# Transformer-like block: two modulated gated feed-forwards around a recurrent mixing layer

A Trainium2 kernel in Tile, and a series of changes to it. Each change is traced through the code, then its result is given.

The kernel keeps 1056 tokens in three column chunks and runs a gated feed-forward, a mixing layer and a second gated feed-forward, with most fp32 matmul operands split into a high and a low float32r half. Weights stream through two tags of `wpool`: five `raw` slots filled by DMA and eight `wh` slots that hold the split halves, consumed by `w_get` in the fixed order `self.order`. Weight tiles in `FAST` use a seven-product block scheme on the combinations `T1` to `T4`, where `T2` overwrites the block `B12`. Side work such as `ada_rest`, `combs` and `ln` is written as generators that `poll` steps when the estimated TensorE time `self.pe` passes their due time. Tile derives the semaphores and slot waits, while TensorE keeps program order through `manual_schedule`, as do VectorE, ScalarE and GpSimd during startup and `ffn_first`.

## The inputs

The reference program's inputs, by name, type and shape:

~~~text
x_prompt: float32 [1, 1024, 1024]
x_sample: float32 [1, 32, 1024]
c_prompt: float32 [1, 1024]
c_sample: float32 [1, 1024]
state_conv: float32 [1, 1, 3, 512]
state_lru: float32 [1, 1, 512]
ln_in_g: float32 [1024]
ln_in_b: float32 [1024]
w_ada: float32 [1, 1024, 9216]
b_ada: float32 [1, 9216]
ln_g: float32 [1, 3, 1024]
ln_b: float32 [1, 3, 1024]
ffn1_w1: float32 [1, 1024, 2816]
ffn1_w3: float32 [1, 1024, 2816]
ffn1_w2: float32 [1, 2816, 1024]
ffn2_w1: float32 [1, 1024, 2816]
ffn2_w3: float32 [1, 1024, 2816]
ffn2_w2: float32 [1, 2816, 1024]
w_in: float32 [1, 1024, 2048]
w_out: float32 [1, 1024, 1024]
conv_w: float32 [1, 4, 512]
conv_b: float32 [1, 512]
lru_wa: float32 [1, 8, 64, 64]
lru_ba: float32 [1, 512]
lru_wx: float32 [1, 8, 64, 64]
lru_bx: float32 [1, 512]
lru_lambda: float32 [1, 512]
sg_ln_g: float32 [1, 512]
sg_ln_b: float32 [1, 512]
sg_w: float32 [1, 4, 128, 128]
sg_b: float32 [1, 4, 128]
~~~

## The kernel

This version passes the check below. Parts that the changes do not touch are left out, as marked.

~~~python
import math
from contextlib import ExitStack
import numpy as np
import concourse.bacc as bacc
import concourse.bass as bass
import concourse.tile as tile
from concourse import mybir
from concourse.bass_utils import run_bass_kernel_spmd
from concourse.masks import make_identity
F32 = mybir.dt.float32
F32R = mybir.dt.float32r
AF = mybir.ActivationFunctionType
ALU = mybir.AluOpType
PSUM = bass.MemoryType.PSUM
DRAM = bass.MemoryType.DRAM
P = 128
D = 1024
K = 8
T = 1056
NP = 1024
NS = 32
FF = 22
ALPHA = float(2.0 ** 0.25)
EPS = 1e-5
CH = [(0, 384), (384, 384), (768, 288)]
PIECES = [(0, 0, 384), (1, 0, 384), (2, 0, 288)]
SEG = [[(0, 384, 0)], [(0, 384, 0)], [(0, 256, 0), (256, 32, 1)]]
_COLS = [("c", 16), ("lnin_g", 8), ("lnin_b", 8), ("b_ada", 72), ("ln_g", 24), ("ln_b", 24),
         ("conv_w", 16), ("conv_b", 4), ("ba", 4), ("bx", 4), ("lam", 4), ("h0", 4),
         ("hist", 12), ("sg_g", 4), ("sg_b", 4)]
COL = {}
# ... lines 32 to 35 left out
NV = _o
BLOCKS = [[0, 1, 2]] + [[b, b + 1] for b in range(3, 19, 2)] + [[19, 20, 21]]
FAST = {1: range(3, FF), 2: range(3, FF)}
PARTS = ["A11", "S2", "A12", "S1", "S3", "A22", "S4", "A21"]
RING, RAWS = 8, 5
STEPS = {
# ... lines 42 to 50 left out
def segs(pc):
    c, a, n = pc
    t = CH[c][0] + a
    p = min(n, NP - t)
    return [(0, p, 0)] + ([(p, n - p, 1)] if n > p else [])
def f_halves(n, block):
    return [(f"f{n}w2", t, h) for h in range(2) for t in block]
def h_halves(n, t):
    if t in FAST[n]:
        return [(f"f{n}", t, p) for p in PARTS]
    return [(f"f{n}w{q}", t, h) for q in (1, 3) for h in range(2)]
def stream_order():
# ... lines 63 to 72 left out
    return s
def raws_of(e):
    nm, t, h = e
    return [(nm, t)] if h in (0, 1) else [(f"{nm}w1", t), (f"{nm}w3", t)]
def raw_order():
    o = []
    for e in stream_order():
        o += [r for r in raws_of(e) if r not in o]
    return o
class Tot:
    pass
class Core:
# ... lines 85 to 97 left out
    def pool(self, name, side=None, **kw):
        es = ExitStack()
        p = es.enter_context(self.tc.tile_pool(name=name, bufs=1, side=side, reuse_waits="tile", **kw))
        return p, es
    def ps(self, name="ps"):
        return self.psum.tile([P, 512], F32, tag="ps", name=name, bufs=8)
    def mm(self, out, a, b, start, stop, passes=1):
        self.nc.tensor.matmul(out, a, b, start=start, stop=stop, skip_group_check=True)
        self.pe += max(out.free_size() / 2.4, 53.0) * passes / 1000.0
    def go(self, gen, kind=None):
        e = [self.pe, gen, kind]
        self.side.append(e)
        return e
    def poll(self):
        for e in list(self.side):
            while e in self.side and e[0] <= self.pe:
                self._step(e)
    def _step(self, e):
        try:
            e[0] = max(e[0], self.pe) + next(e[1])
        except StopIteration:
            self.side.remove(e)
    def drain(self, e, out=False):
        if e[2] is not None:
            for x in [x for x in self.side if x[2] is not None and x[2][0] == e[2][0] and x[2] < e[2]]:
                self.drain(x, True)
        while e in self.side and not (out and self.ln_out.get(e[2])):
            self._step(e)
# ... lines 126 to 141 left out
    def w_raw(self):
        n = self.n_raw
        if n >= len(self.raw_list):
            return
        r = self.wpool.tile([P, 1024], F32, tag="raw", name="raw", bufs=RAWS)
        self.nc.sync.dma_start(r, self.i["wst"][n])
        self.raws[self.raw_list[n]] = r
        self.n_raw += 1
    def split(self, dst_h, dst_l, src, e=None):
        self.nc.scalar.activation(dst_h, src, AF.Copy)
        (e or self.nc.vector).tensor_tensor(dst_l, src, dst_h.bitcast(F32), ALU.subtract)
    def w_tile(self, e):
        home = self.home(e)
        if home is None:
            return self.wpool.tile([P, 2, 512], F32R, tag="wh", name="wh", bufs=RING)
        pool = getattr(self, home[0])
        if home[1] == "wx":
            return pool.tile([P, 2, 512], F32R, tag="wx", name="wx", bufs=2)
# ... lines 160 to 163 left out
    def _tx(self, pool, n):
        t = pool.tile([P, n, 2, 512], F32R, tag="tx", name="wt3", bufs=2)
        return [t[:, i] for i in range(n)]
    def w_source(self, e):
        nm, t, h = e
        if h in (0, 1):
            return self.raws[nm, t][:, h * 512:(h + 1) * 512]
        r = [self.raws[f"{nm}w{q}", t].rearrange("p (a c) -> p a c", a=2) for q in (1, 3)]
        a = {f"A{i + 1}{j + 1}": r[i][:, j] for i in range(2) for j in range(2)}
        G = self.nc.gpsimd
        if h == "S2":
            x = self.wpool.tile([P, 1024], F32, tag="raw", name="wsum", bufs=RAWS)
            self.sums[nm, t] = x
            G.tensor_tensor(x[:, 0:512], a["A21"], a["A22"], ALU.add)
            G.tensor_tensor(x[:, 512:1024], x[:, 0:512], a["A11"], ALU.subtract)
        if h == "S3":
            G.tensor_tensor(a["A11"], a["A11"], a["A21"], ALU.subtract)
        if h == "S4":
            G.tensor_tensor(a["A12"], a["A12"], self.sums[nm, t][:, 512:1024], ALU.subtract)
        x = self.sums.get((nm, t))
        return {"S1": lambda: x[:, 0:512], "S2": lambda: x[:, 512:1024], "S3": lambda: a["A11"],
                "S4": lambda: a["A12"]}.get(h, lambda: a[h])()
    def w_split(self, e=None):
        n = self.n_split
        if n >= len(self.order):
            return
        it = self.order[n]
        e = e or (self.nc.gpsimd if self.window or str(it[2])[0] == "S" else None)
        while not all(r in self.raws for r in raws_of(it)):
            self.w_raw()
        w = self.w_tile(it)
        self.split(w[:, 0, :], w[:, 1, :], self.w_source(it), e)
        self.ws[n] = w
        self.n_split += 1
    def w_get(self, what):
        if len(what) == 2:
            return [self.w_get((*what, h)) for h in range(2)]
        n = self.n_get
        assert self.order[n] == what, (self.order[n], what)
        while self.n_split <= n:
            self.w_split()
        self.n_get += 1
        return self.ws.pop(n)
    def w_rel(self, k=2):
        self.n_rel += k
        while self.n_split < len(self.order):
            it = self.order[self.n_split]
            if sum(self.ring[self.n_rel:self.n_split + 1]) > RING:
                break
            if not self.ring[self.n_split] and (it[0], it[1] in BLOCKS[-1]) not in self.open:
                break
            self.w_split()
        n = self.n_split
        need = {r for e in self.order[:n + 4] for r in raws_of(e)}
        open_ = {r for e in self.order[n:n + 16] for r in raws_of(e)} & set(self.raws)
        room = RAWS - self.ada_live - len(open_) - any(
            e[2] == "S4" and (e[0], e[1]) in self.sums for e in self.order[n:n + 8])
        while room > 0 and self.n_raw < len(self.raw_list) and self.raw_list[self.n_raw] in need:
            self.w_raw()
            room -= 1
    def run(self):
        tc, nc = self.tc, self.nc
        self.const, es0 = self.pool("const")
        self.wpool, es1 = self.pool("wp")
        self.psum, es2 = self.pool("psum", space=PSUM)
        self.psum_close = es2
        es_d = ExitStack()
        self.dram = es_d.enter_context(tc.tile_pool(name="dram", bufs=1, space=DRAM))
        c = self.const
        self.vec = c.tile([P, NV], F32, name="vec")
        self.idn = c.tile([P, P], F32, name="idn")
        self.ones = c.tile([P, P], F32, name="ones")
        self.one_r = c.tile([P, 2, 2], F32R, name="one_r")
        self.half = c.tile([P, 4], F32, name="half")
        self.eps = c.tile([P, 1], F32, name="eps")
        self.mod = c.tile([P, 9, K, 2], F32, name="mod")
        self.AB = c.tile([P, 3, 2, K, 2], F32, name="AB")
        self.A, self.B = self.AB[:, :, 0], self.AB[:, :, 1]
        self.aG = c.tile([P, 3, K], F32, name="aG")
        self.aB = c.tile([P, 3, K], F32, name="aB")
        self.gt = c.tile([P, 3, K, 2], F32, name="gt")
        self.c4 = c.tile([P, K, 4], F32R, name="c4")
        self.cs = c.tile([P, K, 2], F32, name="cs")
        self.st = c.tile([P, 4, 8], F32, name="st")
        self.sp2 = c.tile([P, 4], F32, name="sp2")
        self.sp4 = c.tile([P, 4], F32, name="sp4")
        self.hb = c.tile([P, 8], F32, name="hb")
        self.xh = [c.tile([P, K, n], F32R, name=f"xh{i}") for i, (_, n) in enumerate(CH)]
        self.xl = [c.tile([P, K, n], F32R, name=f"xl{i}") for i, (_, n) in enumerate(CH)]
        self.w_init()
        nc.sync.dma_start(self.vec, self.i["vec"])
        make_identity(nc, self.idn)
        nc.gpsimd.memset(self.ones, 1.0)
        nc.gpsimd.memset(self.half, -0.5)
        nc.gpsimd.memset(self.eps, EPS)
        for v in range(2):
            nc.vector.tensor_copy(self.one_r[:, v, v:v + 1], self.ones[:, 0:1])
            nc.vector.tensor_scalar(self.one_r[:, v, 1 - v:2 - v], self.ones[:, 0:1], 0.0, None, ALU.mult)
        self.apool, es_a = self.pool("a1", side="left")
        self.xacc = [self.apool.tile([P, K, n], F32, name=f"xa{i}") for i, (_, n) in enumerate(CH)]
        E = mybir.EngineType
        with tc.manual_schedule(engines={E.DVE, E.Activation, E.Pool}):
            self.startup()
            gp, es_g = self.pool("g1", side="right")
            self.gpool = gp
            self.ffn_first(1)
        self.b12_free = False
        self.go(self.residual_first())
        bg = self.go(self.ada_rest())
        self.ffn(1, self.go(self.combs()), bg)
        self.drain(bg)
        self.ada_live = False
        with tc.issue_after(self.late.ins):
            self.softplus()
        ln1 = self.last_f(1)
        es_g.close()
        mixr, es_mr = self.pool("mixr", side="right")
        self.mixr = mixr
        self.open.add(("xa", False))
        self.mix(ln1, es_a, es_mr)
        ln2 = self.ln2
        gp, es_g = self.pool("g2", side="right")
        self.gpool = gp
        self.n_s = 6
        self.open.add(("f2w1", False))
        self.ffn_second(ln2)
        self.ffn(2, self.side_combs)
        ln3 = self.last_f(2)
        for e in ln3:
            self.drain(e)
        es_g.close()
        self.es_a2.close()
        es_d.close()
# ... lines 297 to 299 left out
    def v(self, name, a=None, b=None):
        o, e = COL[name]
        if a is None:
            return self.vec[:, o:e]
        return self.vec[:, o + a:o + (a + 1 if b is None else b)]
    def startup(self):
        nc, V, S = self.nc, self.nc.vector, self.nc.scalar
        sp, es = self.pool("start", side="right")
        self.ada_hl = []
# ... lines 309 to 311 left out
        for i in range(9):
            if i < 8:
                t = sp.tile([P, D], F32, name=f"xt{i}")
# ... lines 315 to 317 left out
            else:
                t = self.apool.tile([P, 4, 384], F32, tag="t4", name="xt8", bufs=2).rearrange("p a b -> p (a b)")[:, 0:D]
                nc.sync.dma_start(t[:NS], self.i["x"][NP:T])
            xt.append(t)
        self.nat = 4
        self.ada_nat = []
        for f in range(self.nat):
            w = [self.wpool.tile([P, 1024], F32, tag="wh", name="wnat", bufs=RING) for _ in range(2)]
            for j in range(2):
                nc.sync.dma_start(w[j], self.i["ada0"][2 * f + j].rearrange("p k c -> p (k c)"))
            self.ada_nat.append(w)
            if f == min(1, self.nat - 1):
                self.w_raw()
# ... lines 331 to 337 left out
        mv = sp.tile([P, 9, 2], F32, name="mv")
        rs = sp.tile([P, 9, 2], F32, name="rs")
        def stats(i):
            n = P if i < 8 else NS
            bs = sp.tile([P, 2, 6], F32, tag="bs", name="bs", bufs=2)
# ... lines 343 to 346 left out
        def norm(i):
            n = P if i < 8 else NS
            if i in (5, 8):
                V.tensor_scalar(xt[i][:n], xt[i][:n], mv[:n, i, 0:1], rs[:n, i, 0:1], ALU.subtract, ALU.mult)
                return
            V.scalar_tensor_tensor(rs[:n, i, 1:2], mv[:n, i, 0:1], -1.0, rs[:n, i, 0:1], ALU.mult, ALU.mult)
            S.activation(xt[i][:n], xt[i][:n], AF.Identity, scale=rs[:n, i, 0:1], bias=rs[:n, i, 1:2])
# ... lines 354 to 361 left out
        def out(i, dve):
            c, j = divmod(i, 3)
            m = P if i < 8 else NS
            for h in range(2):
                d = self.xacc[c][:, 4 * h:4 * h + 4, j * P:j * P + m]
                r = banks[i][h].rearrange("p (k t) -> p k t", k=4)[:, :, :m]
                if dve:
                    V.tensor_copy(d, r)
                else:
                    S.activation(d, r, AF.Copy)
# ... lines 372 to 376 left out
                norm(i - 1)
                turn(i - 1)
            if i == 9:
                self.ada_mm(0)
            if i > 1:
                out(i - 2, i > 7)
        for h in range(2):
            self.w_split()
        es.close()
    def ada_raw(self, n):
        while len(self.ada_rw) < n:
            r = self.wpool.tile([P, 1024], F32, tag="raw", name="raw", bufs=RAWS)
            self.nc.sync.dma_start(r, self.i["ada0"][len(self.ada_rw)])
            self.ada_rw.append(r)
    def ada_load(self, dve):
        nc = self.nc
# ... lines 393 to 395 left out
        if f == 6:
            w = [self.wpool.tile([P, 1024], F32R, tag="wh", name="adw", bufs=RING) for _ in range(2)]
        else:
            w = self.gpool.tile([P, 2, D], F32R, tag=("tx", "g")[m], name="adx", bufs=2)
            w = [w[:, 0], w[:, 1]]
        nc.scalar.activation(w[0], r, AF.Copy)
        self.ada_hl.append(w)
        self.n_ada += 1
        def low():
            e = nc.vector if dve else nc.gpsimd
            e.tensor_tensor(w[1], r, w[0].bitcast(F32), ALU.subtract)
        return low
    def ada_mm(self, f):
        ps = self.ps("psa")
        self.rows[f] = ps
        if f < self.nat:
            for k in range(K):
                w = self.ada_nat[f][k // 4][:, k % 4 * 2 * P:(k % 4 + 1) * 2 * P]
                self.mm(ps[0:2, 0:2 * P], self.cs[:, k, :], w, k == 0, k == K - 1, passes=4)
        else:
            for m in range(2):
                w = self.ada_hl[2 * f + m]
                o = slice(m * P, (m + 1) * P)
                for k in range(K):
                    self.mm(ps[0:4, o], self.c4[:, k, :], w[0][:, k * P:(k + 1) * P], k == 0, False)
                for k in range(K):
                    self.mm(ps[0:2, o], self.c4[:, k, 0:2], w[1][:, k * P:(k + 1) * P], False, k == K - 1)
    def ada_row(self, f):
        ps = self.rows[f]
        row = self.apool.tile([4, 2 * P], F32, tag="tot", name="arow", bufs=self.ntot)
        r = 2 if f < self.nat else 4
        self.nc.vector.tensor_copy(row[:r], ps[0:r, 0:2 * P])
        self.rows[f] = row
    def coef(self, s, g, b, sc, sh, f0, f1):
        V = self.nc.vector
# ... lines 431 to 436 left out
    def resid_coef(self, s, g, b):
        V = self.nc.vector
        V.tensor_scalar(self.aG[:, s, :], g, ALPHA, None, ALU.mult)
        V.tensor_scalar(self.aB[:, s, :], b, ALPHA, None, ALU.mult)
    def scale_x(self, s, c, k0, nk, tmp):
        X = self.xacc[c]
        for j in range(nk):
            k = k0 + j
            for (a, w, v) in SEG[c]:
                self.nc.scalar.activation(tmp[:, j, a:a + w], X[:, k, a:a + w], AF.Identity,
                                          scale=self.A[:, s, k, v:v + 1], bias=self.B[:, s, k, v:v + 1])
    def split_x(self, c, k0, nk, tmp, act=False):
        V = self.nc.vector
# ... lines 450 to 455 left out
    def modulate(self, s, c, k0, nk, tmp):
        self.scale_x(s, c, k0, nk, tmp)
        self.split_x(c, k0, nk, tmp, act=True)
    def residual(self, s, c, k):
        X = self.xacc[c]
        return self.nc.scalar.activation(X[:, k, :], X[:, k, :], AF.Identity,
                                         scale=self.aG[:, s, k:k + 1], bias=self.aB[:, s, k:k + 1])
    def rsqrt(self, out, var, scale=1.0):
        n, w = out.shape
        self.nc.vector.tensor_scalar(out, var, scale, EPS, ALU.mult, ALU.add)
        self.nc.gpsimd.tensor_tensor(out, out, self.half[:n, :w], ALU.pow)
    def h_mm(self, ps, w, c, k, first, last):
        n = CH[c][1]
# ... lines 469 to 474 left out
    def ffn_first(self, nf):
        nc, V = self.nc, self.nc.vector
        b_ada = self.v("b_ada").rearrange("p (m k) -> p m k", m=9)
        gb = self.vec[:, COL["lnin_g"][0]:COL["lnin_b"][1]].rearrange("p (a k) -> p a k", a=2)
# ... lines 479 to 492 left out
        def mod_a(f):
            t = self.apool.tile([P, 4, 384], F32, tag="t4", name="t4", bufs=2)
            for c in range(3):
                self.scale_x(0, c, f, 1, t[:, c:c + 1, :CH[c][1]])
            return t
        def mod_b(f, t):
            for c in range(3):
                self.split_x(c, f, 1, t[:, c:c + 1, :CH[c][1]], act=f >= 7)
        def mms(k):
            for q in range(2):
                for c in range(3):
                    self.h_mm(pss[q][c], w[q], c, k, k == 0, k == K - 1)
        w = pss = None
        lows = []
        self.ada_row(0)
        for f in range(K):
            ada_t(f, self.rows.pop(f))
            t = mod_a(f)
            for low in lows:
                low()
            lows.clear()
            if f + 1 < K:
                self.ada_mm(f + 1)
                self.ada_row(f + 1)
            if f == 0:
                w = [self.w_get((f"f{nf}w1", 0))]
                self.w_split(nc.gpsimd)
                self.w_split(nc.gpsimd)
                w.append(self.w_get((f"f{nf}w3", 0)))
                pss = [[self.ps() for _ in range(3)] for _ in range(2)]
            mod_b(f, t)
            for d in (False, True):
                if self.n_ada < 16:
                    lows.append(self.ada_load(d))
            if f == 1:
                self.resid_coef(0, self.v("lnin_g"), self.v("lnin_b"))
            if f >= 5:
                while self.n_raw < 6:
                    self.w_raw()
            if f >= 6:
                self.w_split(nc.gpsimd)
                self.w_split(nc.gpsimd)
            if f:
                mms(f - 1)
# ... lines 537 to 540 left out
        for c in range(3):
            self.glu(g0, c, pss[0][c], pss[1][c])
    def residual_first(self):
        yield 8.0
        for k in range(K):
            for c in range(3):
                i = self.residual(0, c, k)
                self.tc.keep_in_program_order(i)
            yield 3.0
    def glu(self, g, c, p1, p3):
        s = self.silu(c, p1)
        self.glu_end(g, c, s, p3[:, :CH[c][1]])
    def new_s(self):
        return self.gpool.tile([P, 384], F32, tag="s", name="s", bufs=self.n_s)
    def silu(self, c, x):
        n = CH[c][1]
        s = self.new_s()[:, :n]
        self.nc.scalar.activation(s, x[:, :n], AF.Silu)
        return s
    def glu_end(self, g, c, s, x):
        c0, n = CH[c]
        self.nc.vector.tensor_tensor(s, s, x, ALU.mult)
        self.split(g[0][:, c0:c0 + n], g[1][:, c0:c0 + n], s)
    def new_g(self, tag="g"):
        if tag == "t4":
            return [self.apool.tile([P, T], F32R, tag="t4", name="gt", bufs=2) for _ in range(2)]
        g = self.gpool.tile([P, 2, T], F32R, tag=tag, name="g", bufs=2)
        return [g[:, 0], g[:, 1]]
    def ada_rest(self):
        nc, V = self.nc, self.nc.vector
        b_ada = self.v("b_ada").rearrange("p (m k) -> p m k", m=9)
        raws = {}
        def raw(n):
            if n < 56 and n not in raws:
                r = self.wpool.tile([P, 2, 512], F32, tag="raw", name="raw", bufs=RAWS)
                nc.sync.dma_start(r, self.i["ada1"][n])
                raws[n] = r
        raw(0)
        yield 1.0
        for m in (2, 3, 4, 5, 6, 7, 8):
            for h in range(2):
                acc = self.gpool.tile([P, 2, 512], F32, tag="acc", name="acc", bufs=1)
                for q in range(4):
                    n = ((m - 2) * 2 + h) * 4 + q
                    raw(n)
                    raw(n + 1)
                    r = raws.pop(n)
                    for kk in range(2):
                        k = 2 * q + kk
                        for v in range(2):
                            if k == 0:
                                V.tensor_scalar(acc[:, v, :], r[:, kk, :], self.cs[:, k, v:v + 1], None, ALU.mult)
                            else:
                                V.scalar_tensor_tensor(acc[:, v, :], r[:, kk, :], self.cs[:, k, v:v + 1],
                                                       acc[:, v, :], ALU.mult, ALU.add)
                    yield 2.5 if m == 2 else 7.0
                yield 5.0 if m == 2 else 9.0
                ps = self.ps("psm")
                for v in range(2):
                    t = [self.apool.tile([P, 512], F32R, tag="tot", name="acchl", bufs=self.ntot) for _ in range(2)]
                    self.split(t[0], t[1], acc[:, v, :])
                    for q in range(2):
                        self.mm(ps[0:2, :], self.one_r[:, v, :], t[q], v + q == 0, v + q == 2)
                    if v == 0:
                        yield 3.0
                d = self.dram.tile([2, 512], F32, name=f"mrow{m}_{h}")
                for q in range(2):
                    row = self.new_s()[0:2, 0:256]
                    nc.scalar.activation(row, ps[0:2, q * 256:(q + 1) * 256], AF.Copy)
                    nc.gpsimd.dma_start(d[:, q * 256:(q + 1) * 256], row)
                with nc.allow_non_contiguous_dma(reason="a kilobyte of modulation, turned"):
                    for v in range(2):
                        nc.gpsimd.dma_start(self.mod[:, m, 4 * h:4 * h + 4, v], d[v].rearrange("(f p) -> p f", p=P))
                mod = self.mod[:, m, 4 * h:4 * h + 4, :]
                self.late = V.tensor_tensor(mod, mod, b_ada[:, m, 4 * h:4 * h + 4].unsqueeze(2).to_broadcast([P, 4, 2]), ALU.add)
            self.mods.add(m)
            if m % 3 == 2:
                s = m // 3
                f = 0.5 if s != 1 else 1.0
                V.tensor_scalar(self.gt[:, s, :, :], self.mod[:, m, :, :], f, f, ALU.mult, ALU.add)
            if m % 3 == 1:
                s = m // 3
                self.coef(s, self.v("ln_g", (s - 1) * 8, s * 8), self.v("ln_b", (s - 1) * 8, s * 8), m, m - 1, 0, K)
                self.resid_coef(s, self.v("ln_g", (s - 1) * 8, s * 8), self.v("ln_b", (s - 1) * 8, s * 8))
    def H(self, nf, t):
        half = t in self.gs
        ss = self.halves if half else []
        for q in range(half, 2):
            w = self.w_get((f"f{nf}w{(1, 3)[q]}", t))
            ps = [self.ps() for _ in range(3)]
            for k in range(K):
# ... lines 632 to 640 left out
    def g_tag(self, t):
        return "t4" if t == BLOCKS[0][2] else "tx" if t == BLOCKS[-1][2] else "g"
    def p_mm(self, ps, w, x, first, last):
        xh, xl = x
        n = xh.shape[2]
        for k in range(4):
            wh, wl = w[:, 0, k * P:(k + 1) * P], w[:, 1, k * P:(k + 1) * P]
            self.mm(ps[:, :n], wh, xh[:, k, :], first and k == 0, False)
            self.mm(ps[:, :n], wh, xl[:, k, :], False, False)
            self.mm(ps[:, :n], wl, xh[:, k, :], False, last and k == 3)
            self.poll()
    def block(self, i, c):
        return self.xh[c][:, 4 * i:4 * i + 4, :], self.xl[c][:, 4 * i:4 * i + 4, :]
    def comb(self, dst, op, x, y, k, e):
        t, u = self.new_s(), self.new_s()
        for r, i in ((t, 0), (u, 1)):
            e.tensor_tensor(r, x[i][:, k, :].bitcast(F32), y[i][:, k, :].bitcast(F32), op)
        e.tensor_tensor(t, t, u, ALU.add)
        self.split(dst[0][:, k, :], dst[1][:, k, :], t)
    def tx_tile(self):
        t = self.gpool.tile([P, 2, 4, 384], F32R, tag="tx", name="tx", bufs=2)
        return t[:, 0], t[:, 1]
    def combs(self):
        V = self.nc.vector
        B11, B12, B22 = self.block(0, 0), self.block(0, 1), self.block(1, 1)
        yield 2.0
        self.T1 = self.tx_tile()
        for k in range(4):
            self.comb(self.T1, ALU.subtract, B12, B11, k, V)
            yield 2.5
        self.T3 = self.tx_tile()
        for k in range(4):
            self.comb(self.T3, ALU.subtract, B22, B12, k, V)
            yield 2.5
        while not self.b12_free:
            yield 1.0
        self.T2 = B12
        for k in range(4):
            self.comb(self.T2, ALU.add, self.T3, B11, k, V)
            yield 3.0
    def comb_last(self):
        self.T4 = [self.apool.tile([P, 4, 384], F32R, tag="t4", name="T4", bufs=2) for _ in range(2)]
        for k in range(4):
            self.comb(self.T4, ALU.subtract, self.block(1, 0), self.T2, k, self.nc.vector)
    def H_fast(self, nf, t, later=False):
        V, S = self.nc.vector, self.nc.scalar
        n = CH[0][1]
        get = lambda p: self.w_get((f"f{nf}", t, p))
        pa, pb, pc, pf = (self.ps() for _ in range(4))
        sides = [None, None]
        def third(q, i, w):
            if not later:
                if i == 0:
                    sides[q] = self.ps()
                self.p_mm(sides[q], w, self.block(i, 2), i == 0, i == 1)
        def add(out, x, ps):
            V.tensor_tensor(out, x, ps[:, :n], ALU.add)
        B11, B21, B22 = self.block(0, 0), self.block(1, 0), self.block(1, 1)
        a11 = get("A11")
        self.p_mm(pa, a11, B11, True, False)
        s1 = self.new_s()
        S.activation(s1, pa[:, :n], AF.Copy)
# ... lines 703 to 716 left out
        w = get("S1")
        self.p_mm(pc, w, self.T1, True, False)
        self.w_rel(1)
        w = get("S3")
        self.p_mm(pb, w, self.T3, False, True)
        add(s1, s1, pb)
        u4 = self.new_s()
# ... lines 724 to 729 left out
        self.glu_end(g, 0, sa, s1)
        w = get("S4")
        self.p_mm(pc, w, B22, False, True)
        add(u2, u2, pc)
        S.activation(u2, u2, AF.Silu)
# ... lines 735 to 737 left out
        def rest():
            third(1, 0, a21)
            third(1, 1, a22)
            self.glu_end(g, 2, sd, sides[1][:, :CH[2][1]])
# ... lines 742 to 755 left out
    def H_chunks(self, nf, ts, before, half):
        gs, ws = [], []
        self.halves = []
        for t in ts:
            self.gs[t] = self.new_g()
        for c in range(3):
            self.drain(before[c], True)
            if c == 2:
                self.side_combs = self.go(self.combs())
            for j, t in enumerate(ts + [half]):
                pq = []
                for q in range(2 if t != half else 1):
                    if c == 0:
                        ws.append(self.w_get((f"f{nf}w{(1, 3)[q]}", t)))
                    ps = self.ps()
                    for k in range(K):
                        self.h_mm(ps, ws[2 * j + q], c, k, k == 0, k == K - 1)
                    pq.append(ps)
                    if c == 2:
                        self.w_rel()
                if t == half:
                    self.halves.append(self.silu(c, pq[0]))
                else:
                    self.glu(self.gs[t], c, *pq)
        self.gs[half] = None
# ... lines 781 to 789 left out
    def add_gated(self, ps, s, pc, m, tot=None):
        c, a, n = pc
        V = self.nc.vector
        X = self.xacc[c]
        for (o, w, v) in segs(pc):
            V.scalar_tensor_tensor(X[:, m, a + o:a + o + w], ps[:, o:o + w], self.gt[:, s, m, v:v + 1],
                                   X[:, m, a + o:a + o + w], ALU.mult, ALU.add)
        if tot is None:
            return
        J = tot.direct
        if m > J:
            V.tensor_tensor(tot.t[:, :n], X[:, J, a:a + n] if m == J + 1 else tot.t[:, :n], X[:, m, a:a + n], ALU.add)
        if m >= 2 and m - 2 < J:
            self.mean_mm(tot, pc, m - 2)
    def mean_mm(self, tot, pc, k):
# ... lines 805 to 810 left out
    def mean_end(self, tot, pc):
        for k in range(tot.n, tot.direct):
            self.mean_mm(tot, pc, k)
        self.mean_mm(tot, pc, 8)
        return tot.ps
    def total(self, direct=0):
        t = Tot()
        t.direct = direct
        t.t = self.apool.tile([P, 384], F32, tag="tot", name="tot", bufs=self.ntot)
        t.ps, t.n = None, 0
        return t
    def F(self, nf, block):
        s = 0 if nf == 1 else 2
        gs = [self.gs.pop(t) for t in block]
        J = len(block)
        for h in range(2):
            ws = [self.w_get((f"f{nf}w2", t, h)) for t in block]
            for ms in ((0, 1), (2,), (3,)) if h == 0 else ((0,), (1,), (2,), (3,)):
                ps = {m: [self.ps() for _ in range(3)] for m in ms}
# ... lines 830 to 833 left out
                                self.f_mm(ps[m][c], ws[j], gs[j], PIECES[c], 4 * h + m, j == 0, j == J - 1)
                for m in ms:
                    for c in range(3):
                        self.add_gated(ps[m][c], s, PIECES[c], 4 * h + m)
            self.w_rel(J)
    def ffn(self, nf, combs, bg=None):
        for b in BLOCKS[:-1]:
            for t in b:
                if t in self.gs and self.gs[t] is not None:
                    continue
                if t in FAST[nf]:
                    self.H_fast(nf, t)
                else:
                    self.H(nf, t)
            if b == BLOCKS[0]:
                while nf == 1 and 2 not in self.mods:
                    self._step(bg)
                self.b12_free = True
            self.F(nf, b)
            if b == BLOCKS[0]:
                self.drain(combs)
                self.comb_last()
        for t in BLOCKS[-1][:2]:
            self.H_fast(nf, t)
    def last_f(self, nf):
        s = 0 if nf == 1 else 2
        block = BLOCKS[-1]
        third = self.H_fast(nf, block[-1], True)
        self.open.add((f"f{nf}w2", True))
        ws = [[self.w_get((f"f{nf}w2", t, h)) for t in block] for h in range(2)]
        gs = [self.gs.pop(t) for t in block]
        lns, prev = [], None
        for pc in PIECES:
            tot = self.total(2 if nf == 2 and pc == PIECES[-1] else 0)
            for m in range(K):
                if pc[0] == 1 and m == (4 if nf == 1 else 7):
                    third()
                    self.window = nf == 1
                ps = self.ps()
                for j in range(len(block)):
                    self.f_mm(ps, ws[m // 4][j], gs[j], pc, m, j == 0, j == len(block) - 1)
                self.add_gated(ps, s, pc, m, tot)
                if pc == PIECES[-1] and m == 3:
                    self.w_rel(len(block))
                if nf == 2 and pc == PIECES[-1] and m == 1:
                    z = self.apool.tile([P, 4], F32, tag="r", name="z", bufs=2)
                    self.nc.scalar.activation(z[:, 0:1], self.xacc[2][:, 0, 0:1], AF.Sqrt, scale=0.0, bias=self.eps)
            n = 1 if nf == 1 else 3
            if nf == 2 and pc == PIECES[-1]:
                self.w_rel(len(block))
                self.ln_tail(pc, tot, lns)
                return []
            lns.append(self.go(self.ln(pc, n, tot, prev), (n, pc)))
            prev = (n, pc)
        self.w_rel(len(block))
        return lns
    def ln(self, pc, s, tot, prev=None):
        nc, V, S, tc = self.nc, self.nc.vector, self.nc.scalar, self.tc
        c, a, n = pc
        self.ln_out[s, pc] = False
        X = self.xacc[c][:, :, a:a + n]
        H = [slice(0, 4), slice(4, 8)]
# ... lines 896 to 906 left out
        with hp(1):
            for h in range(2):
                t = self.apool.tile([P, 4, 384], F32, tag="t4", name="t4", bufs=2)
# ... lines 910 to 927 left out
        with hp(2):
            r = self.apool.tile([P, 4], F32, tag="r", name="r", bufs=2)
# ... lines 930 to 956 left out
        else:
            d = self.dram.tile([P, K, n], F32, name=f"sp{c}")
            S.dma_start(d, X)
            self.spill.append(d)
    def ln_tail(self, pc, tot, lns):
        nc, V, S, tc = self.nc, self.nc.vector, self.nc.scalar, self.tc
        c, a, n = pc
        X = self.xacc[c]
# ... lines 965 to 977 left out
        q = [self.apool.tile([P, 4, 384], F32, tag="t4", name="t4", bufs=2) for _ in range(2)]
# ... lines 979 to 1002 left out
    def softplus(self):
        V, G, S = self.nc.vector, self.nc.gpsimd, self.nc.scalar
        t = [self.gpool.tile([P, 4], F32, name=f"spt{i}") for i in range(4)]
        lam = self.v("lam")
        ax, z, s, q = t
        V.tensor_scalar(ax, lam, -1.0, None, ALU.mult)
        V.tensor_tensor(ax, lam, ax, ALU.min)
        e = self.gpool.tile([P, 4], F32, name="spe")
        V.memset(e, math.e)
        G.tensor_tensor(z, e, ax, ALU.pow)
        rel = math.log(math.e) - math.log(float(np.float32(math.e)))
        V.tensor_scalar(ax, ax, rel, 1.0, ALU.mult, ALU.add)
        V.tensor_tensor(z, z, ax, ALU.mult)
        V.tensor_scalar(s, z, 2.0, None, ALU.add)
        V.reciprocal(s, s)
        V.tensor_tensor(s, s, z, ALU.mult)
        V.tensor_tensor(q, s, s, ALU.mult)
        V.tensor_scalar(z, q, 1.0 / 17, 1.0 / 15, ALU.mult, ALU.add)
        for d in (13, 11, 9, 7, 5, 3, 1):
            V.tensor_tensor(z, z, q, ALU.mult)
            V.tensor_scalar(z, z, 1.0 / d, None, ALU.add)
        V.tensor_tensor(z, z, s, ALU.mult)
        V.tensor_scalar(q, lam, -1.0, 0.0, ALU.mult, ALU.max)
        V.tensor_scalar(z, z, 4.0, None, ALU.mult)
        V.scalar_tensor_tensor(self.sp2, q, 2.0, z, ALU.mult, ALU.add)
        V.tensor_scalar(self.sp4, self.sp2, -2.0, None, ALU.mult)
        V.tensor_scalar(self.hb[:, 0:4], self.v("ba"), 0.5, None, ALU.mult)
        V.tensor_scalar(self.hb[:, 4:8], self.v("bx"), 0.5, None, ALU.mult)
    def sg_consts(self):
        nc, V, S, G = self.nc, self.nc.vector, self.nc.scalar, self.nc.gpsimd
        r = self.wpool.tile([P, 1024], F32, tag="raw", name="raw", bufs=RAWS)
# ... lines 1034 to 1039 left out
        self.wt = self.mixl.tile([P, 2, 512], F32R, name="wt")
        self.split(self.wt[:, 0, :], self.wt[:, 1, :], w)
        yield 8.0
        self.R = self.mixl.tile([P, 4, P], F32, name="R")
# ... lines 1044 to 1048 left out
    def lru(self, xabs):
        nc, V, S = self.nc, self.nc.vector, self.nc.scalar
        W = 1060
        L = lambda nm, dt=F32: self.mixl.tile([P, 1064], dt, tag="l", name=nm, bufs=7)
        def conv(f):
            xab = xabs[f]
            r = self.wpool.tile([P, 2, P], F32, tag="raw", name="raw", bufs=RAWS)
            nc.sync.dma_start(r, self.i["lruw"][f])
            gw = self.mixl.tile([P, 2, 2, P], F32R, tag="gw", name="gw", bufs=1)
# ... lines 1058 to 1068 left out
        def gates(f, gw, xch, xcl):
# ... lines 1070 to 1077 left out
            d = self.mixr.tile([P, 1064], F32, tag="l", name="d", bufs=1)
# ... lines 1079 to 1098 left out
        def ready(f):
            while f not in self.xa_done:
                yield 1.0
# ... lines 1102 to 1121 left out
    def sgv(self, c, v0):
        nc, V, S, G = self.nc, self.nc.vector, self.nc.scalar, self.nc.gpsimd
        mv = self.mixl.tile([P, 3, 2], F32, tag="vmv", name="vmv", bufs=2)
        rs = self.mixl.tile([P, 3, 2], F32, tag="vrs", name="vrs", bufs=2)
        c0 = CH[c][0]
        rows = [P if c * 3 + j < 8 else NS for j in range(3)]
        for j in range(3):
            n = rows[j]
            bs = self.mixl.tile([P, 6], F32, tag="vbs", name="vbs", bufs=2)
# ... lines 1131 to 1136 left out
        for j in range(3):
            n = rows[j]
            vh = self.wpool.tile([P, 2, 512], F32R, tag="raw", name="vhl", bufs=RAWS)
# ... lines 1140 to 1153 left out
            if n == NS:
                r = self.wpool.tile([P, 1024], F32, tag="raw", name="raw", bufs=RAWS)
# ... lines 1156 to 1160 left out
    def mix(self, ln1, es_a, es_mr):
        nc, V, S = self.nc, self.nc.vector, self.nc.scalar
        self.ya = self.mixr.tile([P, 4, T], F32, name="ya")
        self.xa_done = set()
        xabs = {}
        def new_xab(f, pool, bufs):
            x = pool.tile([P, 1064], F32, tag="l", name="xab", bufs=bufs)
# ... lines 1168 to 1180 left out
        def ga_out(f, c, ps):
            c0, n = CH[c]
            S.activation(self.ya[:, f, c0:c0 + n], ps[:, :n], AF.Gelu_apprx_tanh)
        def us_out(f, c, ps):
            c0, n = CH[c]
            V.tensor_tensor(self.zb[:, f, c0:c0 + n], ps[:, :n], self.zb[:, f, c0:c0 + n], ALU.mult)
# ... lines 1187 to 1222 left out
        self.zb = self.mixl.tile([P, 4, T], F32, name="zb")
# ... lines 1224 to 1230 left out
        for c in range(3):
            v0 = []
            for j in range(3):
# ... lines 1234 to 1243 left out
                t = self.mixl.tile([P, 512], F32, tag="v0", name="v0", bufs=3)
                S.activation(t[:n], ps[:n, :], AF.Copy)
                v0.append(t)
                self.poll()
            sg = self.go(self.sgv(c, v0))
        self.w_rel(8)
        whole(("xa", 3))
        self.drain(sg)
        def to_x(c):
            self.drain(lru)
            c0, n = CH[c]
            for h, src in ((0, self.ya), (1, self.zb)):
                sl = slice(4 * h, 4 * h + 4)
                self.split(self.xh[c][:, sl, :], self.xl[c][:, sl, :], src[:, :, c0:c0 + n])
# ... lines 1258 to 1262 left out
        for c, (c0, n) in enumerate(CH):
            x = self.apool.tile([P, K, n], F32, name=f"xb{c}")
            S.dma_start(x, self.spill[c])
            self.xacc.append(x)
        for k in range(K):
            for c in range(3):
# ... lines 1269 to 1272 left out
        for m in range(4):
            w = self.w_get(("wo", m))
            ps = [self.ps() for _ in range(3)]
            for c in range(3):
# ... lines 1277 to 1282 left out
        for c in range(3):
            for m in range(4, 8):
                if c == 0:
                    ws.append(self.w_get(("wo", m)))
                ps = self.ps()
                for k in range(K):
                    self.h_mm(ps, ws[m - 4], c, k, k == 0, k == K - 1)
                self.add_gated(ps, 1, PIECES[c], m, tots[c])
                if c == 2:
                    self.w_rel()
            self.ln2.append(self.go(self.ln(PIECES[c], 2, tots[c], (2, PIECES[c - 1]) if c else None), (2, PIECES[c])))
    def ffn_second(self, ln2):
        self.gs = {}
        self.b12_free = False
        self.H_chunks(2, [0, 1], ln2, 2)
INS = ["x", "vec", "wst", "ada0", "ada1", "lruw", "sgw", "sgb", "sglg", "sglb"]
OUTS = {"y0": (P, K, CH[0][1]), "y1": (P, K, CH[1][1]), "y2": (P, K, CH[2][1]), "st": (P, 4, 8), "vn": (NS, 512)}
def build(tc, ins, outs):
    core = Core(tc, ins, outs)
    core.spill = []
    with tc.manual_schedule(engines={mybir.EngineType.PE}):
        core.run()
def layout(a):
# ... lines 1306 to 1320 left out
    def ftile(w, j):
        return w[:, j * P:(j + 1) * P].reshape(K, P, P).transpose(1, 0, 2).reshape(P, 1024)
# ... lines 1323 to 1326 left out
    src["xa"], src["ga"], src["us"], wvs = (w_in[:, i * 512:(i + 1) * 512] for i in range(4))
    order = raw_order()
    wst = np.empty((len(order), P, 1024), np.float32)
    for n, (nm, j) in enumerate(order):
        if nm.endswith("w2"):
            wst[n] = src[nm][j * P:(j + 1) * P]
# ... lines 1333 to 1360 left out
def kernel(**inputs):
    arrays = layout(inputs)
    nc = bacc.Bacc("TRN2", target_bir_lowering=False, num_devices=1, dynamic_dma_scratch_size=1024)
    ins = {n: nc.dram_tensor(n, arrays[n].shape, F32, kind="ExternalInput").ap() for n in INS}
    outs = {n: nc.dram_tensor(n, s, F32, kind="ExternalOutput").ap() for n, s in OUTS.items()}
# ... lines 1366 to 1371 left out
    def rows(a):
        return np.ascontiguousarray(a.transpose(2, 1, 0).reshape(a.shape[2], 512))
# ... lines 1374 to 1378 left out
~~~

## The check

Each version is built for the chip and then run in the instruction-level simulator with its race detector on. The run must end, and the outputs must be finite and agree with the reference within bounds. A version can fail by a data race (a PSUM bank conflict among them), a semaphore race, a deadlock, NaN or inf, wrong values, a read of memory that it has not written, or a refusal by the build. The simulator fills memory that was never written with NaN and refuses most reads of bytes that still belong to an earlier tile. Tile gives a tile its slot at its first write; tiles of one tag take their slots in the order in which the code first writes them, while other ready work may be reordered; a deadlock over slots is found when the kernel is built.

## Change 1, to the kernel above

~~~diff
--- before.py
+++ after.py
@@ -272,7 +272,6 @@
         bg = self.go(self.ada_rest())
         self.ffn(1, self.go(self.combs()), bg)
         self.drain(bg)
-        self.ada_live = False
         with tc.issue_after(self.late.ins):
             self.softplus()
         ln1 = self.last_f(1)
@@ -287,7 +286,7 @@
         self.n_s = 6
         self.open.add(("f2w1", False))
         self.ffn_second(ln2)
-        self.ffn(2, self.side_combs)
+        self.ffn(2, self.go(self.combs()))
         ln3 = self.last_f(2)
         for e in ln3:
             self.drain(e)
~~~

The change no longer clears `ada_live` after `self.drain(bg)`, and passes `ffn(2, ...)` a newly started `combs()` generator in place of `self.side_combs`. Two things are to be checked: whether every `raw` tile still gets a slot in first-write order with `room` one smaller, and whether the `T1`, `T3` and `T2` that `H_fast` reads come from unmodified `B12` with two `combs()` generators started.

`ada_live` enters only the `room` line of `w_rel`, so leaving it set costs one prefetched tile. `w_split` loads what it lacks through `while not all(r in self.raws for r in raws_of(it))`, which ignores `room`, and `raw_list` keeps its order. No more tiles than before are open at each `raw` write, so that place holds.

`H_chunks` starts one `combs()` at `c == 2` and `run` a second; `poll` steps the older first, and both bind `self.T3`. The newer binds its `T3` after yields of 2.0 + 4 × 2.5 = 12 µs. The 24 `h_mm` calls left for t = 2, three matmuls of 0.12 to 0.16 µs each, take 10.6 µs, and then `b12_free` is true.

The older generator, already in its `yield 1.0` loop, writes `T2` for k = 0 into `B12`. The newer then binds a fresh `tx` tile and writes k = 0 only. Before it writes k = 1, 2.5 µs later, the older evaluates `self.T3` again and reads k = 1 of the fresh tile. Those bytes still belong to the slot's earlier tile. The newer `T3` is also computed from the overwritten `B12`, but the refused read ends the run before any values are compared.

Verdict: it reads memory that it has not written, or goes out of bounds.

Result: the version read memory that it had not written, or went out of bounds.

~~~text
RuntimeError: Attempt to read data for sbuf tensor tx_11798 (id: 954) accessed memory that's potentially conflicting with
  - tx_11597 (line 660, 
~~~

## Change 2, to the kernel above

~~~diff
--- before.py
+++ after.py
@@ -287,7 +287,7 @@
         self.n_s = 6
         self.open.add(("f2w1", False))
         self.ffn_second(ln2)
-        self.ffn(2, self.side_combs)
+        self.ffn(2, self.go(self.combs()))
         ln3 = self.last_f(2)
         for e in ln3:
             self.drain(e)
~~~

The change passes `ffn(2, ...)` a newly started `combs()` generator instead of `self.side_combs`, which `H_chunks` still starts. Two things are to be checked: whether every read of `B12` for `T1` and `T3` precedes the write of `T2` into it, and whether each `tx` tile of the two generators finds one of the two slots released by readers that come earlier in program order.

`T1` and `T3` read `B12`, and `self.T2 = B12` is written once `b12_free` is true, which `ffn` sets after the `H` passes of block 0. `H_chunks` starts its generator 40 `h_mm` calls before `run` starts the other. The newer one reads `B12` for the last k of `T3` 2.0 + 7 × 2.5 = 19.5 µs after its start. Only 24 `h_mm` calls, 10.6 µs at three matmuls each, lie before `b12_free`. So the older generator writes `T2` for k = 0 while the newer still has `B12` to read, and the newer `T3` comes out wrong.

Slots exist: four `tx` tiles share two, and the third and fourth each follow a tile whose accesses are already emitted. The name is the trouble. `comb(self.T2, ALU.add, self.T3, B11, k, V)` looks `self.T3` up at every k. After the older generator's k = 0 the newer binds `self.T3` to the fourth tile and fills k = 0; its k = 1 is due 2.5 µs later. The older's k = 1 falls in between and reads bytes of the fourth tile that nobody has written and that still belong to the old `T3`. This refusal precedes any comparison of values.

Verdict: it reads memory that it has not written, or goes out of bounds.

Result: the version read memory that it had not written, or went out of bounds.

~~~text
RuntimeError: Attempt to read data for sbuf tensor tx_11798 (id: 954) accessed memory that's potentially conflicting with
  - tx_11597 (line 661, 
~~~

## Change 3, to the kernel above

This one passes the check and is taken as given; a later change starts from it.

~~~diff
--- before.py
+++ after.py
@@ -215,12 +215,8 @@
             self.w_split()
         n = self.n_split
         need = {r for e in self.order[:n + 4] for r in raws_of(e)}
-        open_ = {r for e in self.order[n:n + 16] for r in raws_of(e)} & set(self.raws)
-        room = RAWS - self.ada_live - len(open_) - any(
-            e[2] == "S4" and (e[0], e[1]) in self.sums for e in self.order[n:n + 8])
-        while room > 0 and self.n_raw < len(self.raw_list) and self.raw_list[self.n_raw] in need:
+        while self.n_raw < len(self.raw_list) and self.raw_list[self.n_raw] in need:
             self.w_raw()
-            room -= 1
     def run(self):
         tc, nc = self.tc, self.nc
         self.const, es0 = self.pool("const")
@@ -267,7 +263,6 @@
             gp, es_g = self.pool("g1", side="right")
             self.gpool = gp
             self.ffn_first(1)
-        self.b12_free = False
         self.go(self.residual_first())
         bg = self.go(self.ada_rest())
         self.ffn(1, self.go(self.combs()), bg)
@@ -287,7 +282,7 @@
         self.n_s = 6
         self.open.add(("f2w1", False))
         self.ffn_second(ln2)
-        self.ffn(2, self.side_combs)
+        self.ffn(2, self.go(self.combs()))
         ln3 = self.last_f(2)
         for e in ln3:
             self.drain(e)
@@ -661,16 +656,16 @@
         t = self.gpool.tile([P, 2, 4, 384], F32R, tag="tx", name="tx", bufs=2)
         return t[:, 0], t[:, 1]
     def combs(self):
-        V = self.nc.vector
+        G, V = self.nc.gpsimd, self.nc.vector
         B11, B12, B22 = self.block(0, 0), self.block(0, 1), self.block(1, 1)
         yield 2.0
         self.T1 = self.tx_tile()
         for k in range(4):
-            self.comb(self.T1, ALU.subtract, B12, B11, k, V)
+            self.comb(self.T1, ALU.subtract, B12, B11, k, G)
             yield 2.5
         self.T3 = self.tx_tile()
         for k in range(4):
-            self.comb(self.T3, ALU.subtract, B22, B12, k, V)
+            self.comb(self.T3, ALU.subtract, B22, B12, k, G)
             yield 2.5
         while not self.b12_free:
             yield 1.0
@@ -760,8 +755,6 @@
             self.gs[t] = self.new_g()
         for c in range(3):
             self.drain(before[c], True)
-            if c == 2:
-                self.side_combs = self.go(self.combs())
             for j, t in enumerate(ts + [half]):
                 pq = []
                 for q in range(2 if t != half else 1):
@@ -837,6 +830,7 @@
                         self.add_gated(ps[m][c], s, PIECES[c], 4 * h + m)
             self.w_rel(J)
     def ffn(self, nf, combs, bg=None):
+        self.b12_free = False
         for b in BLOCKS[:-1]:
             for t in b:
                 if t in self.gs and self.gs[t] is not None:
@@ -1293,7 +1287,6 @@
             self.ln2.append(self.go(self.ln(PIECES[c], 2, tots[c], (2, PIECES[c - 1]) if c else None), (2, PIECES[c])))
     def ffn_second(self, ln2):
         self.gs = {}
-        self.b12_free = False
         self.H_chunks(2, [0, 1], ln2, 2)
 INS = ["x", "vec", "wst", "ada0", "ada1", "lruw", "sgw", "sgb", "sglg", "sglb"]
 OUTS = {"y0": (P, K, CH[0][1]), "y1": (P, K, CH[1][1]), "y2": (P, K, CH[2][1]), "st": (P, 4, 8), "vn": (NS, 512)}
~~~

## Change 4, to the kernel above

~~~diff
--- before.py
+++ after.py
@@ -579,7 +579,7 @@
         yield 1.0
         for m in (2, 3, 4, 5, 6, 7, 8):
             for h in range(2):
-                acc = self.gpool.tile([P, 2, 512], F32, tag="acc", name="acc", bufs=1)
+                acc = self.wpool.tile([P, 2, 512], F32, tag="raw", name="acc", bufs=RAWS)
                 for q in range(4):
                     n = ((m - 2) * 2 + h) * 4 + q
                     raw(n)
@@ -661,7 +661,7 @@
         t = self.gpool.tile([P, 2, 4, 384], F32R, tag="tx", name="tx", bufs=2)
         return t[:, 0], t[:, 1]
     def combs(self):
-        V = self.nc.vector
+        G, V = self.nc.gpsimd, self.nc.vector
         B11, B12, B22 = self.block(0, 0), self.block(0, 1), self.block(1, 1)
         yield 2.0
         self.T1 = self.tx_tile()
~~~

The change allocates `acc` in `ada_rest` from the `raw` tag of `wpool` instead of its own tag in `gpool`, and binds an unused `G` in `combs`. Two things are to be checked: whether `room` leaves enough of the `RAWS` slots for `acc` and the generator's two loads together, and whether no `raw` first write waits on `acc` while its final `split` sits behind that write.

`room` subtracts one for `ada_live`, so open weights may hold four of five `raw` slots. After t = 2 come the `f1w2` items, h = 0 for t = 0, 1, 2 and then h = 1, so three raws stay until their h = 1 splits, and `room` admits them. `ada_rest` issues `raw(n)` and `raw(n + 1)` before the first write of `acc`. That is 3 + 2 = 5, and `acc` is the sixth.

The two loads are read only by the instructions that write `acc`. An `f1w2` raw leaves when its h = 1 half goes into a `wh` tile. The eight `wh` slots hold four halves of t = 2, three `f1w2` halves of h = 0 and the last half of t = 1, all awaiting TensorE.

The generator emits its `psm` matmuls 1.0 + 4 × 2.5 + 5.0 = 16 µs after its start; the 48 `h_mm` calls of t = 1, three matmuls each, take 21 µs. TensorE keeps program order, so the matmuls that free those slots stand behind `psm`, which reads the split of `acc`. `acc` waits for `raw`, `raw` for `wh`, `wh` for TensorE, and TensorE for `acc`.

Verdict: it deadlocks.

Result: the version deadlocked.

~~~text
DeadlockException: Deadlock detected!
Tile acc_943 (needed by I-946, InstTensorScalarPtr from kernel.py::592) is waiting for a slot of tag 'raw' of pool 'wp' (bufs=5); all of that tag's slots are held by raw_903, raw_905, raw_907, raw_932, raw_944.
Tile wh_1223 (needed by I-1224, InstActivation from kernel.py::151) is waiting for a slot of tag 'wh' (without tag= or offset=, a tile's tag is its name) of pool 'wp' (bufs=8); all of that tag's slots are held by wh_1063, wh_1132, wh_852, wh_891, wh_894, wh_897, wh_900, wh_995.
If the tiles on a line above must be live at the same time, raise bufs= for their tag or give some of them another tag.
  line 1366, in kernel: with tile.TileContext(nc) as tc:
~~~

## Change 5, on top of change 3

~~~diff
--- before.py
+++ after.py
@@ -215,8 +215,12 @@
             self.w_split()
         n = self.n_split
         need = {r for e in self.order[:n + 4] for r in raws_of(e)}
-        while self.n_raw < len(self.raw_list) and self.raw_list[self.n_raw] in need:
+        open_ = {r for e in self.order[n:n + 16] for r in raws_of(e)} & set(self.raws)
+        room = RAWS - 2 * self.ada_live - len(open_) - any(
+            e[2] == "S4" and (e[0], e[1]) in self.sums for e in self.order[n:n + 8])
+        while room > 0 and self.n_raw < len(self.raw_list) and self.raw_list[self.n_raw] in need:
             self.w_raw()
+            room -= 1
     def run(self):
         tc, nc = self.tc, self.nc
         self.const, es0 = self.pool("const")
~~~

The change restores the `room` limit on raw prefetch in `w_rel`, subtracting two slots rather than one while `ada_live` is set. Two things are to be checked: whether prefetched weights, `wsum` and the loads of `ada_rest` together fit the `RAWS` slots in first-write order, and whether `w_split` can still load each raw it needs, without waiting on later readers, when `room` is zero or less.

While `ada_live` is set, `room` is 5 - 2 minus the open raws and a live `wsum`, so `w_rel` stops at three weight tiles. `open_` scans 16 items and so counts every loaded raw that still has an unsplit item. When `S2` allocates `wsum`, the next four items belong to the same t, so only its two raws are open: 2 + 1 = 3. `ada_rest` holds `raw(n)` and `raw(n + 1)`; the readers of `raw(n - 1)` were emitted a step earlier. Three and two fill the five slots exactly, and each first write finds a slot whose readers are already emitted. After `drain(bg)` the term is zero, and `room` is computed as in the first kernel, which passes.

`room` guards only the loop in `w_rel`. `w_split` calls `self.w_raw()` under `while not all(r in self.raws for r in raws_of(it))`, whatever `room` is. `raw_list` follows `order`, so such a load goes no further than the current item, and every earlier item is already split. What is open then is two raws with `wsum` in a `FAST` tile, or at most three `f1w2` raws in a block of three. With the two loads of `ada_rest` that is again five, and none waits on a later reader.

Verdict: it passes the check.

Result: the version passed the check.

## Change 6, on top of change 5

~~~diff
--- before.py
+++ after.py
@@ -283,7 +283,6 @@
         ln2 = self.ln2
         gp, es_g = self.pool("g2", side="right")
         self.gpool = gp
-        self.n_s = 6
         self.open.add(("f2w1", False))
         self.ffn_second(ln2)
         self.ffn(2, self.go(self.combs()))
@@ -379,8 +378,8 @@
                 self.ada_mm(0)
             if i > 1:
                 out(i - 2, i > 7)
-        for h in range(2):
-            self.w_split()
+        for h in range(4):
+            self.w_split(nc.gpsimd if h > 1 else None)
         es.close()
     def ada_raw(self, n):
         while len(self.ada_rw) < n:
~~~

The change drops `self.n_s = 6` before the second feed-forward pass and makes four weight splits at the end of `startup`, the last two with GpSimd, instead of two. Two things are to be checked: whether the earlier `n_s` gives enough `s` slots for `halves`, `H_fast` and `combs`, and whether the `wh` slots for all four splits are released by reads issued before them.

In the second pass `halves` keeps three `s` tiles and a `comb` step two; dropping the line leaves them the first pass's `n_s`. Those tiles are written long after `ffn_first`, where the build already meets a circle.

Eight `wnat` tiles fill `wh`; `ada_mm(0)` frees two before the four splits, and the other two splits wait for `ada_mm(1)`. Turn 0 then still splits two more items, whose readers come after `ffn_first`. With `ada_mm(3)` done in turn 2, six slots hold weights. The two `ada_load` calls for `f == 6` write `w[0]` of two `adw` pairs: eight of eight.

In turn 3 `low()` on GpSimd first writes a `w[1]`, the ninth tile. Each `w[0]` is read by its own `low()`, the instruction that writes its `w[1]`, and later by `ada_mm(6)`, so neither leaves before its `w[1]` has a slot. The t = 0 tiles carry four k each, so the earliest leave after `mms(3)`. Its k = 3 operand comes from `split_x` in turn 3 on VectorE, which keeps program order and stands at the second `low()`, whose `w[1]` follows the ninth tile in tag order. The last two weights leave after `ffn_first`. No slot comes free.

Verdict: it deadlocks.

Result: the version deadlocked.

~~~text
DeadlockException: Deadlock detected!
Tile raw_738 (needed by I-739, InstDMACopy from kernel.py::147) is waiting for a slot of tag 'raw' (without tag= or offset=, a tile's tag is its name) of pool 'wp' (bufs=5); all of that tag's slots are held by raw_448, raw_452, raw_506, raw_511, raw_736.
Tile adw_509 (needed by I-545, InstTensorTensor from kernel.py::404) is waiting for a slot of tag 'wh' of pool 'wp' (bufs=8); all of that tag's slots are held by adw_508, adw_513, wh_346, wh_349, wh_352, wh_355, wh_388, wh_391.
If the tiles on a line above must be live at the same time, raise bufs= for their tag or give some of them another tag.
  line 1362, in kernel: with tile.TileContext(nc) as tc:
~~~

## Change 7, on top of change 5

~~~diff
--- before.py
+++ after.py
@@ -510,15 +510,12 @@
             for low in lows:
                 low()
             lows.clear()
+            if f == 0:
+                w = [self.w_get((f"f{nf}w1", 0)), self.w_get((f"f{nf}w3", 0))]
+                pss = [[self.ps() for _ in range(3)] for _ in range(2)]
             if f + 1 < K:
                 self.ada_mm(f + 1)
                 self.ada_row(f + 1)
-            if f == 0:
-                w = [self.w_get((f"f{nf}w1", 0))]
-                self.w_split(nc.gpsimd)
-                self.w_split(nc.gpsimd)
-                w.append(self.w_get((f"f{nf}w3", 0)))
-                pss = [[self.ps() for _ in range(3)] for _ in range(2)]
             mod_b(f, t)
             for d in (False, True):
                 if self.n_ada < 16:
~~~

The change fetches both first-pass weights and allocates `pss` before `ada_mm(1)`, and drops the two explicit GpSimd splits that stood between the fetches. Two things are to be checked: whether the `wh` slots that `w_get` needs are freed by `ada_nat` reads issued before that point, and whether the eight `ps` slots suffice for six `pss` tiles and the `psa` tile of each `ada_mm`.

Eight `wnat` tiles fill `wh`; `ada_mm(0)` frees two, and the two splits of `startup` take them for `f1w1`. `w_get((f"f{nf}w3", 0))` now splits twice while six `wnat` and two `f1w1` tiles hold all eight slots, so no read issued earlier frees one. The slots come from `ada_mm(1)`, issued directly afterwards on TensorE. It reads `cs` and `ada_nat[1]`, both written in `startup`, and none of the new tiles, whose first reader is `mms(0)` in turn 1. ScalarE and VectorE wait at the splits while TensorE runs `ada_mm(1)`; two `wnat` tiles leave and the splits go on. `ada_row(1)` follows them on VectorE, and `ada_mm(1)` does not need it. The subtraction now runs on VectorE instead of GpSimd with the same operands.

`self.ps()` takes no slot; a `pss` tile takes one at its first write in `mms(0)`. That stays behind `ada_mm(1)` and `ada_mm(2)`, so the order of first writes in `ps` is unchanged. The `psa` of each `ada_mm` is read by its `ada_row`, and the `psa` of each `ada_t` by VectorE inside `ada_t`, before the next `ada_row`, so at most two are unread at a time: six `pss` and two `psa` make eight of eight.

Verdict: it passes the check.

Result: the version passed the check.
